# A change to a kernel

A Trainium2 kernel in raw Bass. Each change is traced through the code before it is run; then its result is given, and at the end why.

## The inputs

From the reference program:

~~~python
D_MODEL = 1024
BATCH = 1
SEQ = 512
DEPTH = 2
CHUNK = 64
Q_BLOCK = 128
N_HEADS = 8
QK_NOPE_DIM = 128
QK_ROPE_DIM = 64
V_HEAD_DIM = 128
Q_LORA_RANK = 512
KV_LORA_RANK = 256
ROPE_THETA = 10000.0
MAX_POS_OFFSET = 16384
CONV_WIDTH = 3
D_FF = ((8 * D_MODEL // 3 + 255) // 256) * 256
RMS_EPS = 1e-6
N_MLA_LAYERS = (DEPTH + 1) // 2
N_CONV_LAYERS = DEPTH // 2
MLA_IN_DIM = Q_LORA_RANK + KV_LORA_RANK + QK_ROPE_DIM
kernel_name = "hybrid_mla_shortconv_swiglu_trunk"
_drawn_inputs = setup_inputs
def setup_inputs(seed: int = 0) -> dict:
    key = jax.random.key(seed)
    ks = jax.random.split(key, 24)
    def w(k, shape, fan_in):
        return jax.random.normal(k, shape, jnp.float32) * (fan_in ** -0.5)
    def gain(k, shape):
        return 1.0 + 0.05 * jax.random.normal(k, shape, jnp.float32)
    x = jax.random.normal(ks[0], (BATCH, SEQ, D_MODEL), jnp.float32)
    offset = jax.random.randint(ks[1], (BATCH, 1), 0, MAX_POS_OFFSET, dtype=jnp.int32)
    positions = (offset + jnp.arange(SEQ, dtype=jnp.int32)[None, :]).astype(jnp.int32)
    L_a, L_b = N_MLA_LAYERS, N_CONV_LAYERS
    return {
        "x": x,
        "positions": positions,
        "mla_norm": gain(ks[2], (L_a, D_MODEL)),
        "mla_w_in": w(ks[3], (L_a, D_MODEL, MLA_IN_DIM), D_MODEL),
        "mla_g_cq": gain(ks[4], (L_a, Q_LORA_RANK)),
        "mla_g_ckv": gain(ks[5], (L_a, KV_LORA_RANK)),
        "mla_w_uq": w(ks[6], (L_a, Q_LORA_RANK, N_HEADS * (QK_NOPE_DIM + QK_ROPE_DIM)), Q_LORA_RANK),
        "mla_w_ukv": w(ks[7], (L_a, KV_LORA_RANK, N_HEADS * (QK_NOPE_DIM + V_HEAD_DIM)), KV_LORA_RANK),
        "mla_w_o": w(ks[8], (L_a, N_HEADS * V_HEAD_DIM, D_MODEL), N_HEADS * V_HEAD_DIM),
        "conv_norm": gain(ks[9], (L_b, D_MODEL)),
        "conv_w_in": w(ks[10], (L_b, D_MODEL, 3 * D_MODEL), D_MODEL),
        "conv_w": w(ks[11], (L_b, CONV_WIDTH, D_MODEL), CONV_WIDTH),
        "conv_w_out": w(ks[12], (L_b, D_MODEL, D_MODEL), D_MODEL),
        "ffn_norm": gain(ks[13], (DEPTH, D_MODEL)),
        "ffn_w_gate": w(ks[14], (DEPTH, D_MODEL, D_FF), D_MODEL),
        "ffn_w_up": w(ks[15], (DEPTH, D_MODEL, D_FF), D_MODEL),
        "ffn_w_down": w(ks[16], (DEPTH, D_FF, D_MODEL), D_FF),
        "final_norm": gain(ks[17], (D_MODEL,)),
    }
def setup_inputs(seed=0):
    import zlib
    import numpy as np
    out = dict(_drawn_inputs(seed))
    spreads = {}
    factors = {'mla_norm': 3.256,
     'mla_g_cq': 5.611,
     'mla_g_ckv': 3.639,
     'ffn_norm': 3.196,
     'conv_norm': 4.398}
    for name, (base, spread) in spreads.items():
        noise = np.random.default_rng([zlib.crc32(name.encode()), seed]).standard_normal(out[name].shape)
        drawn = base * np.exp(spread * noise) if base else spread * noise
        out[name] = __import__('jax').numpy.asarray(drawn.astype(out[name].dtype))
    for name, factor in factors.items():
        out[name] = (out[name] * factor).astype(out[name].dtype)
    return out
~~~

## The kernel

This version passes the check below. Parts that the changes do not touch are left out, as marked.

~~~python
from collections import Counter
from contextlib import ExitStack, contextmanager
import math
import numpy as np
import concourse.bass as bass
from concourse import mybir
F32 = mybir.dt.float32
F32R = mybir.dt.float32r
I32 = mybir.dt.int32
ALU = mybir.AluOpType
ACT = mybir.ActivationFunctionType
AX_X = mybir.AxisListType.X
ds = bass.ds
P = 128
SEQ = 512
TOK = SEQ // P
D = 1024
KD = D // P
HEADS, NOPE, ROPE, VDIM = 8, 128, 64, 128
QRANK, KVRANK = 512, 256
KQ, KKV = QRANK // P, KVRANK // P
D_FF = (8 * D // 3 + 255) // 256 * 256
KF = D_FF // P
CONV = 3
EPS = 1e-6
SCALE = 1.0 / math.sqrt(NOPE + ROPE)
HALF = ROPE // 2
SLOT = KD * 2 * P
# ... lines 29 to 41 left out
FREQ, SIGN, HALF_PI, HEAD_MASK = N_VEC, N_VEC + 1, N_VEC + 2, N_VEC + 3
N_COLS = N_VEC + 5
# ... lines 44 to 52 left out
K_PAIRS = KD // 2
HT = SEQ // 2
BLOCK = K_PAIRS * P
X_B11, X_B12, X_B21, X_B22, X_T1, X_T2, X_T3, X_T4, X_FORMS = range(9)
X_PAIR = X_FORMS * HT
TILE_BYTES = SEQ * 4
PHASE = 256
PLACE = 32
SUMS_AT = [0, 6 * TILE_BYTES]
FORMS_AT = 12 * TILE_BYTES + PLACE
INNER_AT = FORMS_AT + 2 * K_PAIRS * X_PAIR * 4
INNER_HI_AT = PLACE
# ... lines 65 to 70 stand in the diff
PI_BELOW = 3.1415925
# ... lines 72 to 77 stand in the diff
LATENT_BANKS, KEY_BANK, CQ_BANKS = (4, 5), 6, (1, 2, 0, 3)
W_O_BANKS, DOWN_BANKS, CONV_OUT_BANKS = ((4, 5), (2, 6)), ((4, 5), (6, 7)), ((0, 1), (2, 3))
GATE_BANK, UP_BANK = 4, 0
ROUND_USES = dict(b0=6, b1=3, b2=3, b3=3, b4=2, b5=2, b6=2, b7=4)
PROB = [[h * 1280 + x for x in (0, 128, 384, 768)] for h in range(2)]
def two_pi_parts():
    rest, parts = 2 * math.pi, []
# ... lines 85 to 90 left out
class Tally:
    def __init__(self):
        self.base, self.here, self.per, self.i = Counter(), Counter(), {}, None
    def add(self, name, k=1):
        self.here[name] += k
        return self.now(name)
    def now(self, name):
        n = self.base[name] + self.here[name]
        per = self.per.get(name, 0)
        return n if self.i is None or not per else self.i * per + n
# ... lines 101 to 115 left out
def build(nc, x, head_in, positions, weights_in, out):
    with ExitStack() as ctx:
        def sb(name, cols, dt=F32):
            return ctx.enter_context(nc.sbuf_tensor(name, [P, cols], dt))
        def sem(name):
            return ctx.enter_context(nc.semaphore(name))
# ... lines 122 to 125 left out
        vec, xT = head[:, 0:N_COLS], head[:, N_COLS:N_COLS + KD * SEQ]
        numbers = sb("numbers", 9 * TOK + 4)
        assert (nc.sbuf_base - arena_at) % PHASE == 0
        def placed(name, at, cols, dt=F32R):
            return nc.alloc_sbuf_tensor_at(name, [P, cols], dt, offset=arena_at + at)
        a_hi, a_lo = (placed(n, MIXER_IN_AT + i * KD * TILE_BYTES, KD * SEQ) for i, n in enumerate(("a_hi", "a_lo")))
        mid_hi, mid_lo = (placed(n, at, MID_TILES * SEQ) for n, at in zip(("mid_hi", "mid_lo"), MID_AT))
        oo_hi, oo_lo = (placed(n, at, HEADS * SEQ) for n, at in zip(("oo_hi", "oo_lo"), HEAD_OUT_AT))
        u_hi, u_lo = (placed(n, at, KD * SEQ) for n, at in zip(("u_hi", "u_lo"), CONV_AT))
        inner, inner_lo = placed("inner", INNER_AT, KF * SEQ, F32), placed("inner_lo", INNER_AT, KF * SEQ)
        inner_hi = placed("inner_hi", INNER_HI_AT, KF * SEQ)
        x_hi, x_lo = (placed(n, FORMS_AT + i * K_PAIRS * X_PAIR * 4, K_PAIRS * X_PAIR) for i, n in enumerate(("x_hi", "x_lo")))
# ... lines 138 to 143 stand in the diff
        block_hi, block_lo = ([t[:, i * SLOT:(i + 1) * SLOT] for t in split_slots] for i in range(2))
        w_hi, w_lo = ([t[:, PLACE // 4 + i * SLOT:PLACE // 4 + (i + 1) * SLOT] for t in split_slots] for i in range(2))
        work = sb("work", 6 * SEQ)
        cos = sb("cos", SEQ)
        rstd = sb("rstd", SEQ)
        acc = sb("acc", SEQ)
        ident, ones = sb("ident", P), sb("ones", P)
        row_max, exp_bias, row_sum, row_inv = (placed(n, SOFTMAX_AT + 32 * i, 8, F32)
                                               for i, n in enumerate(("row_max", "exp_bias", "row_sum", "row_inv")))
        (token_rms, token_sum, x_scale, x_scale2, latent_sum, latent_rms, latent_scale, query_sum, query_scale) = (
            numbers[:, k * TOK:(k + 1) * TOK] for k in range(9))
        eps, act_scratch = numbers[:, 9 * TOK:9 * TOK + 1], numbers[:, 9 * TOK + 1:9 * TOK + 2]
# ... lines 156 to 161 stand in the diff
        x_tokens = [work[:, j % 3 * D:(j % 3 + 1) * D] for j in range(TOK)]
        query_squares = [acc[:, :], sq[:, :], work[:, 3 * SEQ:4 * SEQ], work[:, 4 * SEQ:5 * SEQ]]
        def piece(t, i):
            s, c0, c1 = FIRST_PIECES[i]
            return t[s][:, c0:c1]
        def final_x(m):
            return raw[m // TOK][:, m % TOK * SEQ:(m % TOK + 1) * SEQ]
# ... lines 169 to 174 stand in the diff
        def gain(name, m):
            return vec[:, ds(m + VEC[name], 1)] if not isinstance(m, int) else vec[:, VEC[name] + m:VEC[name] + m + 1]
        SWAPPED = ((slice(0, ROPE), slice(ROPE, P)), (slice(ROPE, P), slice(0, ROPE)))
        def tap(t, m):
            return vec[:, VEC["conv_w"] + t * KD + m:VEC["conv_w"] + t * KD + m + 1]
# ... lines 180 to 191 left out
        hi_split = [sem(f"hi_split{s}") for s in range(2)]
        w_split = [sem(f"w_split{s}") for s in range(2)]
        piece_split[3], piece_split[4] = w_split
        chunk_done = [sem(f"chunk_done{s}") for s in range(2)]
        drained = [sem(f"drained{b}") for b in range(8)]
# ... lines 197 to 199 left out
        taps_started = sem("taps_started")
# ... lines 201 to 227 left out
        out_stored = sem("out_stored")
        formed = [sem(f"formed{s}") for s in range(2)]
        sums_hi = [sem(f"sums_hi{s}") for s in range(2)]
        sums_split = [sem(f"sums_split{s}") for s in range(2)]
# ... lines 232 to 237 stand in the diff
        own = sem("own")
        block = ctx.enter_context(nc.Block())
        @block.sync
        def _(sp):
            T = Tally()
            def load_x(i):
                cols = slice(N_COLS + X_PIECES[i][0] * SEQ if i else 0, N_COLS + X_PIECES[i][1] * SEQ)
                sp.dma_start(head[:, cols], head_in[:, cols]).then_inc(x_loaded[i], 16)
            def load(s, c, n=SLOT):
                wait(sp, w_split[s], T.add(f"slot{s}") - 1)
# ... lines 248 to 255 left out
            def load_piece(i):
                sl, c0, c1 = FIRST_PIECES[i]
                sp.dma_start(piece(raw, i), weights_in[sl, :, c0:c1]).then_inc(piece_loaded[i], 16)
# ... lines 259 to 293 left out
        def _(pool):
# ... lines 295 to 297 left out
            def do(instruction):
                instruction.then_inc(own, 1)
                n[0] += 1
                pool.wait_ge(own, n[0])
# ... lines 302 to 310 left out
            key, turned_key, part = tile(work, 0), tile(work, 1), tile(work, 2)
            pool.wait_ge(trig_done, 3)
            pool.wait_ge(drained[KEY_BANK], 1)
# ... lines 314 to 316 left out
            pool.tensor_tensor(turned_key, turned_key, part, ALU.add).then_inc(key_rotated, 1)
# ... lines 318 to 320 left out
            def split(s, n=SLOT):
                pool.wait_ge(hi_split[s], T.add(f"slot{s}") - 1)
                pool.tensor_tensor(w_lo[s][:, 0:n], raw[s][:, 0:n], w_hi[s][:, 0:n], ALU.subtract).then_inc(w_split[s], 1)
            T = Tally()
            T.add("slot0", 3)
            T.add("slot1", 3)
            split(0, UQ_N)
            T.add("rope")
            with T.loop(pool, PAIRS - 1, slot0=1, slot1=1, rope=1):
# ... lines 330 to 335 stand in the diff
            T = Tally()
            def open_bank(b):
                wait(pe, drained[b], T.add(f"b{b}") - 1)
            def taken(b):
                pe.wait_ge(drained[b], T.now(f"b{b}"))
            def product(o, lhs, rhs, start, stop):
                pe.matmul(o, lhs[0], rhs[0], start=start, stop=False, skip_group_check=True)
                pe.matmul(o, lhs[0], rhs[1], start=False, stop=False, skip_group_check=True)
                return pe.matmul(o, lhs[1], rhs[0], start=False, stop=stop, skip_group_check=True)
            def slot(s, c0):
# ... lines 346 to 351 left out
            def chunk(s, banks, buf, ks=range(KD), first=True, last=True, ready=None, n0=0):
                pe.wait_ge(w_split[s], T.add(f"slot{s}"))
                if first:
                    for b in banks:
                        open_bank(b)
                k_tiles(s, banks, buf, ks, first, last, ready, n0).then_inc(chunk_done[s], 1)
            def k_tiles(s, banks, buf, ks, first, last, ready=None, n0=0):
                for n, k in enumerate(ks):
                    if ready is not None and buf is X:
                        pe.wait_ge(x_split, ready + k // 2 * 2 + 1)
                    elif ready is not None:
                        pe.wait_ge(operand_ready, ready + k + 1)
                    for m, b in enumerate(banks):
                        mm = product(bank[b][:, :], slot(s, ((n0 + n) * len(banks) + m) * P), operand(buf, k),
                                     first and n == 0, last and n == len(ks) - 1)
                return mm
            def stat(b, tiles):
                if tiles:
                    pe.wait_ge(squares_added, T.add("added", tiles))
                open_bank(b)
                pe.matmul(bank[b][:, :], ones[:, :], acc[:, :], start=True, stop=True).then_inc(stat_summed, 1)
            def token_stat(b, squares):
                open_bank(b)
                for j in range(TOK):
                    mm = pe.matmul(bank[b][:, j:j + 1], squares[:, j * P:(j + 1) * P], ones[:, 0:1], start=True, stop=True)
                mm.then_inc(stat_summed, 1)
            def spread(b, diagonals):
                open_bank(b)
                for j in range(TOK):
                    pe.wait_ge(token_scales, T.add("scales"))
                    mm = pe.matmul(bank[b][:, j * P:(j + 1) * P], ones[:, :], diagonals[:, j * P:(j + 1) * P], start=True, stop=True)
# ... lines 383 to 390 left out
            for i, (k0, k1) in enumerate(((0, 1), (1, 2), (2, 4), (4, KD))):
                pe.wait_ge(piece_split[i], 1)
                mm = k_tiles(0, LATENT_BANKS, A, range(k0, k1), k0 == 0, k1 == KD, 0, n0=k0)
# ... lines 394 to 412 left out
            made = KD
            def key(s, h):
                b = K_BANKS[h]
                open_bank(b)
                for k in range(KKV):
                    mm = product(bank[b][:, :], slot(s, (k * 4 + h) * P), operand(LATENT, k), k == 0, k == KKV - 1)
# ... lines 419 to 421 left out
            def query(s, m, latents=None):
                b = Q_BANKS[m]
                open_bank(b)
                for k in range(KQ):
                    if latents is not None:
                        pe.wait_ge(drained[latents[k][0]], latents[k][1])
                    mm = product(bank[b][:, :], slot(s, (k * 3 + m) * P), operand(A, k), k == 0, k == KQ - 1)
# ... lines 429 to 472 left out
            def heads(turned, values_taken):
                for b, n in values_taken:
                    pe.wait_ge(drained[b], n)
                for h, o in enumerate(HEAD_BANKS):
# ... lines 477 to 479 left out
                    for j in range(TOK):
                        v0, p0, n = VV + (j * 2 + h) * VDIM, PT[h] + j * SEQ, SEQ - j * P
                        mm = product(bank[o][:, j * P:], tuple(t[:, v0:v0 + VDIM] for t in MID),
# ... lines 483 to 499 left out
            with T.loop(pe, PAIRS - 1, slot0=1, slot1=1, rope=1, probs=8, **ROUND_USES):
# ... lines 501 to 509 left out
                pe.wait_ge(w_split[1], T.add("slot1"))
# ... lines 511 to 517 left out
            def output(s, m, ks):
# ... lines 519 to 521 left out
                for k in ks:
                    mm = product(bank[b][:, :], slot(s, (k * 2 + m) * P), operand(HEAD_OUT, k), k == 0, k == HEADS - 1)
                return mm
            early, half = range(HEADS - 2), (HEADS - 2) // 2
            pe.wait_ge(w_split[0], T.add("slot0"))
# ... lines 527 to 530 left out
            pe.wait_ge(w_split[1], T.add("slot1"))
# ... lines 532 to 539 left out
            last_two = range(HEADS - 2, HEADS)
            output(0, 0, last_two)
            output(0, 1, last_two).then_inc(chunk_done[0], 1)
            output(1, 1, early[half:])
            output(1, 0, last_two)
# ... lines 545 to 557 stand in the diff
                for b in range(b0, b0 + 4):
                    open_bank(b)
                block_product(p, blocks, 1, X_B11, True).then_inc(product_done[1], 1)
                pe.wait_ge(sums_split[s], T.add(f"sums{s}"))
                block_product(q, block_sums, 0, X_T1, True).then_inc(product_done[5], 1)
                block_product(r, blocks, 2, X_B21, True).then_inc(product_done[2], 1)
                pe.wait_ge(product_copied, T.add("copied"))
                block_product(p, block_sums, 1, X_T2, False).then_inc(product_done[6], 1)
                pe.wait_ge(product_copied, T.add("copied"))
                block_product(q, block_sums, 2, X_B22, False).then_inc(product_done[3], 1)
                block_product(t, blocks, 3, X_T4, True)
                pe.wait_ge(product_copied, T.add("copied"))
                block_product(p, blocks, 0, X_T3, False).then_inc(chunk_done[s], 1)
            def ffn(made):
# ... lines 572 to 574 left out
                pe.wait_ge(x_split, T.add("x", 2 * K_PAIRS))
                with T.loop(pe, KF // 2 - 1, slot0=1, slot1=1, sums0=1, sums1=1, copied=6,
                            b0=1, b1=1, b2=1, b3=1, b4=1, b5=1, b6=1, b7=1):
                    winograd(0, GATE_BANK)
                    winograd(1, UP_BANK)
                with T.loop(pe, 2, slot0=3, slot1=3, b4=1, b5=1, b6=1, b7=1):
                    for c in range(6):
# ... lines 582 to 584 left out
                        else:
                            pe.wait_ge(w_split[c % 2], T.add(f"slot{c % 2}"))
                            for m, b in enumerate(banks):
                                for n, k in enumerate(ks):
                                    if c < 3 and m == 0:
                                        pe.wait_ge(operand_ready, made + k + 1)
                                    mm = product(bank[b][:, :], slot(c % 2, (n * 2 + m) * P), operand(INNER, k), False, k == KF - 1)
# ... lines 592 to 601 stand in the diff
                    chunk(s, CONV_OUT_BANKS[s], CONV_IN, ready=made)
            made += KD
            made = ffn(made)
            for j in range(TOK):
# ... lines 606 to 621 left out
        def _(act):
            T = Tally()
            def split(s, n=SLOT):
                k = T.add(f"slot{s}")
                act.wait_ge(raw_loaded[s], (k - 1) * 16)
                act.wait_ge(chunk_done[s], k - 1)
                act.activation(w_hi[s][:, 0:n], raw[s][:, 0:n], ACT.Copy).then_inc(hi_split[s], 1)
            def rms(b, width):
                act.wait_ge(stat_summed, T.add("stat"))
                act.activation(bank[b][:, :], bank[b][:, :], ACT.Sqrt, bias=eps[:, 0:1], scale=1.0 / width).then_inc(rms_done, 1)
            def token_rms_of(b, width):
                act.wait_ge(stat_summed, T.add("stat"))
                act.activation(token_rms[:, :], bank[b][:, 0:TOK], ACT.Sqrt, bias=eps[:, 0:1], scale=1.0 / width).then_inc(drained[b], 1)
            def take(dst, src, scale=1.0):
                act.activation(dst, src, ACT.Copy, scale=scale).then_inc(hi_taken, 1)
# ... lines 637 to 640 left out
            def banks_used(uses):
                for b, n in uses.items():
                    T.add(b, n)
# ... lines 644 to 793 left out
            def x_operands(k, banks, norm, split_next):
                buf, half = x_form[k % 2], X_PAIR // 2
                def part_hi(n):
                    cols = slice(k * X_PAIR + n * half, k * X_PAIR + (n + 1) * half)
# ... lines 798 to 818 left out
            def blocks_hi(s):
                k = T.add(f"slot{s}")
                act.wait_ge(formed[s], T.add(f"formed{s}"))
                act.wait_ge(chunk_done[s], k - 1)
                act.activation(block_hi[s][:, :], raw[s][:, :], ACT.Copy).then_inc(hi_split[s], 1)
            def sums_hi_of(s):
                act.activation(s_hi[s][:, :], sums, ACT.Copy).then_inc(sums_hi[s], 1)
            def copy(g, n):
                b = (GATE_BANK, UP_BANK)[g] + (n == 5)
                act.wait_ge(product_done[n], T.add(f"p{n}"))
                act.activation(copies[g][(1, 5, 6).index(n)], bank[b][:, 0:HT], ACT.Copy).then_inc(product_copied, 1)
            def copy_last(g):
                b = (GATE_BANK, UP_BANK)[g]
                act.wait_ge(drained[b + 2], T.add(f"b{b + 2}"))
                act.wait_ge(chunk_done[g], T.now(f"slot{g}"))
                act.activation(copies[g][0], bank[b][:, 0:HT], ACT.Copy).then_inc(drained[b], 1)
                T.add(f"b{b}")
# ... lines 836 to 861 left out
            def ffn(layer):
# ... lines 863 to 866 left out
                act.wait_ge(drained[1], T.add("b1"))
                for m in range(2):
                    act.activation(tile(work, 3 + m), tile(work, 3 + m), ACT.Silu).then_inc(silu_done, 1)
# ... lines 870 to 882 left out
                ready = layer * (KF - 2)
                inner_his(range(2), ready)
                copy(1, 6)
                inner_his(range(2, HELD), ready)
                copy_last(1)
                inner_his(range(HELD, 12), ready)
                split(1)
                inner_his(range(12, KF), ready)
                banks_used({f"b{b}": rest for g in (GATE_BANK, UP_BANK) for b in (g + 1, g + 3)})
# ... lines 892 to 907 stand in the diff
            act.wait_ge(token_scaled, 1)
            for j in range(TOK):
                act.wait_ge(tokens_turned, j + 1)
                act.activation(y_half(j, 1), bank[j][:, :], ACT.Copy, scale=query_scale[:, j:j + 1]).then_inc(right_ready, 1)
        @block.vector
        def _(v):
            T = Tally()
            def do(instruction):
                instruction.then_inc(step, 1)
                T.add("step")
            def settle():
                v.wait_ge(step, T.now("step"))
            def drain(b, instruction):
                instruction.then_inc(drained[b], 1)
                T.add(f"b{b}")
            def ready(instruction):
                instruction.then_inc(operand_ready, 1)
                T.add("operand")
            def all_ready():
                v.wait_ge(operand_ready, T.now("operand"))
            def landed(*banks):
                for b in banks:
                    v.wait_ge(drained[b], T.now(f"b{b}"))
            def done(s):
                v.wait_ge(chunk_done[s], T.now(f"slot{s}"))
            def split(s, n=SLOT):
                v.wait_ge(hi_split[s], T.add(f"slot{s}") - 1)
                v.tensor_tensor(w_lo[s][:, 0:n], raw[s][:, 0:n], w_hi[s][:, 0:n], ALU.subtract).then_inc(w_split[s], 1)
            def at(t, m):
                return t[:, ds(m * SEQ, SEQ)]
# ... lines 938 to 944 left out
            def clear_acc():
                wait(v, squares_added, T.now("added"))
                do(v.memset(acc[:, :], 0.0))
                settle()
# ... lines 949 to 954 left out
            def inverse_rms(b):
                v.wait_ge(rms_done, T.add("rms"))
                drain(b, v.reciprocal(rstd[:, :], bank[b][:, :]))
                landed(b)
            def scaled(m, b):
                drain(b, v.tensor_tensor(tile(work, m), bank[b][:, :], rstd[:, :], ALU.mult))
            def taken():
                v.wait_ge(hi_taken, T.add("taken"))
            def lo(dst, src, hi):
                return v.tensor_tensor(dst, src, hi, ALU.subtract)
            def rotate(dst, tmp, src, b=None):
                do(v.tensor_tensor(dst, src, cos[:, :], ALU.mult))
                for to, of in SWAPPED:
                    part = v.tensor_tensor(tmp[to, :], src[of, :], sin[of, :], ALU.mult)
# ... lines 969 to 1066 left out
            def rotary_queries():
# ... lines 1068 to 1072 left out
                for h in range(2):
                    for half in (0, ROPE):
                        own_dims, other = (slice(half + g * HALF, half + (g + 1) * HALF) for g in (h, 1 - h))
# ... lines 1076 to 1149 left out
            def add_result(b, m):
                drain(b, v.tensor_tensor(at(xT, m), bank[b][:, :], at(xT, m), ALU.add))
            def add_scaled(b, m):
                t = tile(work, b % 2)
                drain(b, v.tensor_tensor(t, bank[b][:, :], rstd[:, :], ALU.mult))
                landed(b)
                v.tensor_tensor(at(xT, m), t, at(xT, m), ALU.add).then_inc(result_added, 1)
                T.add("result")
            def added():
                v.wait_ge(result_added, T.now("result"))
# ... lines 1160 to 1164 left out
            def x_forms(k):
                buf = x_form[k % 2]
                b11, b12, b21, b22, t1, t2, t3, t4 = (buf[:, n * HT:(n + 1) * HT] for n in range(X_FORMS))
                v.wait_ge(x_scaled, T.add("scaled", 2))
                do(v.tensor_tensor(t1, b12, b11, ALU.subtract))
                do(v.tensor_tensor(t3, b22, b12, ALU.subtract))
                settle()
# ... lines 1172 to 1177 stand in the diff
                v.wait_ge(x_hi_made, T.add("x"))
                v.tensor_tensor(x_lo[:, cols], x_form[k % 2][:, own], x_hi[:, cols], ALU.subtract).then_inc(x_split, 1)
            def mixer_out(all_banks):
                for c in range(K_PAIRS):
                    banks = all_banks[c % 2]
                    done(c % 2)
                    for h, b in enumerate(banks):
                        add_result(b, 2 * c + h)
                    if c < K_PAIRS - 1:
                        split(c % 2)
                    x_rest_of(c, 0)
                    x_forms(c)
                    add_squares([tile(work, 4), tile(work, 5)])
                    if c == K_PAIRS - 1:
                        split(c % 2)
                    x_rest_of(c, 1)
            def forms(s):
                blocks = [raw[s][:, k * BLOCK:(k + 1) * BLOCK] for k in range(4)]
                s1, s2, s4 = (sums[:, k * BLOCK:(k + 1) * BLOCK] for k in range(3))
                a21, a11, a12, a22 = blocks
                v.wait_ge(raw_loaded[s], T.now(f"slot{s}") * 16)
                wait(v, sums_split[1 - s], T.now(f"sums{1 - s}"))
                do(v.tensor_tensor(s1, a21, a22, ALU.add))
                settle()
                do(v.tensor_tensor(s2, s1, a11, ALU.subtract))
                do(v.tensor_tensor(a21, a11, a21, ALU.subtract))
                settle()
                v.tensor_tensor(s4, a12, s2, ALU.subtract).then_inc(formed[s], 1)
# ... lines 1206 to 1211 stand in the diff
                forms(0)
                done(0)
                inverse_rms(4)
                scaled(3, 0)
                scaled(4, 1)
# ... lines 1217 to 1219 left out
                for b in range(2):
                    v.wait_ge(silu_done, T.add("silu"))
                    drain(2 + b, v.tensor_tensor(tile(inner, b), bank[2 + b][:, :], tile(work, 3 + b), ALU.mult))
                landed(2, 3)
            def gate_times_rms(m, banks):
                landed(*banks)
                t = tile(work, 3 + m)
                v.tensor_tensor(t, t, rstd[:, :], ALU.mult).then_inc(gate_scaled, 1)
            def top_left(g, dst):
                v.wait_ge(product_copied, T.add("copied"))
                v.wait_ge(product_done[2], T.add("p2"))
                b = (GATE_BANK, UP_BANK)[g] + 2
                drain(b, v.tensor_tensor(dst(0, 0), bank[b][:, 0:HT], copies[g][0], ALU.add))
            def top_right(g, dst):
                v.wait_ge(product_copied, T.add("copied", 2))
                v.wait_ge(product_done[3], T.add("p3"))
                b = (GATE_BANK, UP_BANK)[g] + 1
                drain(b, v.tensor_tensor(dst(0, 1), bank[b][:, 0:HT], copies[g][2], ALU.add))
            def bottom(g, dst):
                done(g)
                b = (GATE_BANK, UP_BANK)[g]
                v.wait_ge(drained[b], T.add(f"b{b}"))
                do(v.tensor_tensor(dst(1, 1), copies[g][0], copies[g][1], ALU.add))
                drain(b + 3, v.tensor_tensor(dst(1, 0), bank[b + 3][:, 0:HT], copies[g][0], ALU.add))
            def inner_product(f, m, banks):
# ... lines 1245 to 1247 left out
                v.tensor_tensor(t, t, tile(work, 3 + m), ALU.mult).then_inc(inner_ready, 1)
                T.add("inner")
            def winograd_round(f, last=False):
# ... lines 1251 to 1267 left out
                else:
                    forms(1)
                top_right(1, up_half)
                inner_product(f, 0, (UP_BANK + 1, UP_BANK + 2))
                if last:
# ... lines 1273 to 1284 stand in the diff
                    ready(lo(tile(inner_lo, m), tile(inner, m), tile(inner_hi, m)))
            def ffn(name):
                plain_round()
                with T.loop(v, KF // 2 - 2, slot0=1, slot1=1, sums0=1, sums1=1, copied=6, p2=2, p3=2, silu=2,
                            inner=2, step=8, b0=1, b1=1, b2=1, b3=1, b4=1, b5=1, b6=1, b7=1) as i:
# ... lines 1290 to 1295 left out
                def weigh(ms):
                    for m in ms:
                        v.tensor_scalar(final_x(m), tile(xT, m), gain("final_norm", m), None, ALU.mult).then_inc(weighted, 1)
                def down_round(m, last):
                    for c in range(6):
                        if c % 3 == 2:
                            pair = c // 3
                            banks, ms = DOWN_BANKS[pair], [m + (2 * pair + k) for k in range(2)]
                            v.wait_ge(tile_summed, T.add("summed"))
# ... lines 1305 to 1319 left out
                        if last and c in (2, 3):
                            v.wait_ge(w_split[c % 2], T.now(f"slot{c % 2}"))
# ... lines 1322 to 1325 left out
                if name:
                    with T.loop(v, 2, slot0=3, slot1=3, summed=2, result=4, b4=1, b5=1, b6=1, b7=1, step=4, squared=4, added=4, operand=4) as i:
                        down_round(i * 4, False)
                else:
                    down_round(0, False)
                    down_round(4, True)
# ... lines 1332 to 1371 stand in the diff
            v.reciprocal(query_scale[:, :], token_rms[:, :]).then_inc(token_scaled, 1)
            v.wait_ge(token_scaled, 1)
            for j in range(TOK):
                v.wait_ge(tokens_turned, TOK + j + 1)
                v.tensor_scalar(y_half(j, 0), bank[TOK + j][:, :], query_scale[:, j:j + 1], None, ALU.mult).then_inc(left_ready, 1)
def columns(w, cols):
    return w.reshape(-1, P, w.shape[1])[:, :, cols].transpose(1, 0, 2).reshape(P, -1)
def block_order(chunk):
    a = chunk.reshape(P, K_PAIRS, 2, 2, P)
    return np.concatenate([a[:, :, k, m].reshape(P, -1) for k, m in ((0, 1), (0, 0), (1, 0), (1, 1))], axis=1)
def weight_stream(w):
    def span(c0, n=2 * P):
        return list(range(c0, c0 + n))
# ... lines 1385 to 1391 left out
        return columns(weight, [c for at, n in parts for g in (h, h + 1) for c in span(g * sum(n for _, n in parts) + at, n)])
    queries = [pair(uq, h, ((0, NOPE), (NOPE, HALF), (NOPE + HALF, HALF))) for h in range(0, HEADS, 2)]
    latents = [pair(ukv, h, ((0, NOPE), (NOPE, VDIM))) for h in range(0, HEADS, 2)]
    for q, kv in zip(queries, latents):
        yield from (q, kv)
    for m in range(KD // 2):
        yield columns(w["mla_w_o"][0], span(m * 2 * P))
    for layer in range(2):
# ... lines 1400 to 1406 stand in the diff
            for part in ("ffn_w_gate", "ffn_w_up"):
                chunk = columns(w[part][layer], span(f * 2 * P))
                yield block_order(chunk) if f else chunk
        for m in range(KD // 2):
            for ks in DOWN_K:
                yield columns(w["ffn_w_down"][layer][ks[0] * P:(ks[-1] + 1) * P], span(m * 2 * P))
def kernel(**inputs):
# ... lines 1414 to 1417 left out
    weights = np.zeros((len(chunks), P, SLOT), np.float32)
    for c, chunk in enumerate(chunks):
# ... lines 1420 to 1439 left out
~~~

## The check

Each version is built for the chip and then run in the instruction-level simulator with its race detector on. The run must end, and the outputs must be finite and agree with the reference within bounds. A version can fail by a data race, a semaphore race, a deadlock, NaN or inf, wrong values, a read of memory that it has not written, or a refusal by the build. The simulator fills memory that was never written with NaN and refuses most reads of bytes that still belong to an earlier tile.

## Change 1, to the kernel above

~~~diff
--- before.py
+++ after.py
@@ -65,6 +65,8 @@
 HELD = 5
 MIXER_IN_AT = 2 * MID_TILES * TILE_BYTES + PLACE
 MID_AT = [i * MID_TILES * TILE_BYTES + PLACE for i in range(2)]
+TAIL_FORMS_AT = [FORMS_AT, FORMS_AT + KD * TILE_BYTES]
+MIX_AT = INNER_AT + 2 * KD * TILE_BYTES
 CONV_AT = HEAD_OUT_AT = (INNER_AT, INNER_AT + KD * TILE_BYTES)
 SIN_AT, SQ_AT, SOFTMAX_AT = (INNER_AT + (2 * KD + i) * TILE_BYTES for i in range(3))
 ARENA = INNER_AT + KF * TILE_BYTES
@@ -72,6 +74,7 @@
 ROUND = 1.5 * 2.0 ** 23
 FIRST_PIECES = ((0, 0, 256), (0, 256, 512), (0, 512, 1024), (0, 1024, 2048), (1, 0, KR_N))
 X_PIECES = ((0, 1), (1, 2), (2, 4), (4, 6), (6, KD))
+SPLITS_BETWEEN = 19
 WARM_UP = 13
 MASKED = -float(2.0 ** 93)
 Q_BANKS, K_BANKS, V_BANKS, TURNED, HEAD_BANKS = (4, 5, 6), (1, 2), (4, 5), ((7, 0, 7, 0), (7, 0, 6, 0)), (3, 7)
@@ -138,6 +141,9 @@
         s_hi, s_lo = ([placed(f"{n}{s}", SUMS_AT[s] + i * 3 * BLOCK * 4, 3 * BLOCK) for s in range(2)]
                       for i, n in enumerate(("s_hi", "s_lo")))
         x_form = [placed(f"x_form{i}", SUMS_AT[i], X_PAIR, F32) for i in range(2)]
+        conv_form = [placed(f"conv_form{i}", INNER_AT + i * X_PAIR * 4, X_PAIR, F32) for i in range(2)]
+        tail_hi, tail_lo = (placed(n, at, KD * SEQ) for n, at in zip(("tail_hi", "tail_lo"), TAIL_FORMS_AT))
+        mix = placed("mix", MIX_AT, 6 * SEQ, F32)
         sin, sq = placed("sin", SIN_AT, SEQ, F32), placed("sq", SQ_AT, SEQ, F32)
         raw = [sb(f"raw{s}", SLOT) for s in range(2)]
         split_slots = [sb(f"split{s}", 2 * SLOT + (PHASE, PLACE)[s] // 4, F32R) for s in range(2)]
@@ -156,6 +162,7 @@
         bank = [ctx.enter_context(nc.psum_tensor(f"bank{b}", [P, SEQ], F32)) for b in range(8)]
         A, MID, HEAD_OUT = (a_hi, a_lo), (mid_hi, mid_lo), (oo_hi, oo_lo)
         CONV_IN, INNER, X = (u_hi, u_lo), (inner_hi, inner_lo), (x_hi, x_lo)
+        TAIL_FORMS = (tail_hi, tail_lo)
         LATENT = tuple(t[:, CKV:CKV + KKV * SEQ] for t in HEAD_OUT)
         def tile(t, m, n=SEQ):
             return t[:, m * SEQ:m * SEQ + n]
@@ -169,6 +176,8 @@
         def y_half(j, half):
             return xT[:, j * D + half * SEQ:j * D + (half + 1) * SEQ]
         sums = work[:, 0:3 * BLOCK]
+        rstd2 = tile(work, 3)
+        mix_b, mix_y, mix_u = ([tile(mix, w + b) for b in range(2)] for w in (0, 2, 4))
         copies = [[t[:, g * HT:(g + 1) * HT] for t in (work[:, 5 * SEQ:6 * SEQ], acc, cos)] for g in range(2)]
         def gate_half(m, half):
             return work[:, (3 + m) * SEQ + half * HT:(3 + m) * SEQ + (half + 1) * HT]
@@ -232,6 +241,7 @@
         product_done = {n: sem(f"product{n}_done") for n in (1, 2, 3, 5, 6)}
         product_copied = sem("product_copied")
         x_scaled, x_formed, x_hi_made, x_split = sem("x_scaled"), sem("x_formed"), sem("x_hi_made"), sem("x_split")
+        part_summed, part_scaled, u_made = sem("part_summed"), sem("part_scaled"), sem("u_made")
         gate_scaled, result_added = sem("gate_scaled"), sem("result_added")
         inner_ready = sem("inner_ready")
         step = sem("step")
@@ -330,6 +340,22 @@
                 split(1, UKV_N)
                 pool.wait_ge(rope_ready, T.add("rope"))
                 split(0)
+            split(1)
+            T.add("slot0", SPLITS_BETWEEN)
+            T.add("slot1", SPLITS_BETWEEN)
+            def scaled(tiles, scale):
+                pool.wait_ge(part_summed, T.add("summed"))
+                for t in tiles:
+                    pool.tensor_tensor(t, t, scale, ALU.mult).then_inc(part_scaled, 1)
+            for c in range(1, 12):
+                part = c % 3
+                if part == 1 and c > 3:
+                    scaled(mix_b, rstd[:, :])
+                if part == 2 and c > 3:
+                    scaled(mix_y, rstd2)
+                if part == 0 or c == 2:
+                    T.add("summed", int(c > 2))
+                split((c + 1) % 2)
             split(1)
         @block.tensor
         def _(pe):
@@ -545,13 +571,19 @@
             output(1, 1, last_two).then_inc(chunk_done[1], 1)
             for s in range(2):
                 chunk(s, W_O_BANKS[s], HEAD_OUT)
-            def winograd(s, b0):
+            def x_block(k, form):
+                n = k * X_PAIR + form * HT
+                return tuple(t[:, n:n + HT] for t in X)
+            def conv_block(k, form):
+                buf, n = (A, form) if form < 4 else (TAIL_FORMS, form - 4)
+                return tuple(t[:, k * 2 * SEQ + n * HT:k * 2 * SEQ + (n + 1) * HT] for t in buf)
+            def winograd(s, b0, x_of=x_block):
                 p, q, r, t = b0, b0 + 1, b0 + 2, b0 + 3
                 def block_product(b, weights, block, form, start):
                     for k in range(K_PAIRS):
-                        c, n = block * BLOCK + k * P, k * X_PAIR + form * HT
-                        mm = product(bank[b][:, 0:HT], tuple(w[:, c:c + P] for w in weights),
-                                     tuple(x[:, n:n + HT] for x in X), start and k == 0, k == K_PAIRS - 1)
+                        c = block * BLOCK + k * P
+                        mm = product(bank[b][:, 0:HT], tuple(w[:, c:c + P] for w in weights), x_of(k, form),
+                                     start and k == 0, k == K_PAIRS - 1)
                     return mm
                 blocks, block_sums = (block_hi[s], block_lo[s]), (s_hi[s], s_lo[s])
                 pe.wait_ge(w_split[s], T.add(f"slot{s}"))
@@ -592,10 +624,12 @@
                                 mm.then_inc((tile_summed, chunk_done[c % 2])[m], 1)
                 return made + KF
             made = ffn(made)
-            for c in range(12):
-                chunk(c % 2, [2 * (c % 3), 2 * (c % 3) + 1], A, ready=made if c == 0 else None)
-                if c == 0:
-                    stat(6, KD)
+            chunk(0, [0, 1], A, ready=made)
+            stat(6, KD)
+            chunk(1, [2, 3], A)
+            pe.wait_ge(x_split, T.add("x", K_PAIRS))
+            for c in range(2, 12):
+                winograd(c % 2, (GATE_BANK, UP_BANK)[c % 2], conv_block)
             made += KD
             with T.loop(pe, 2, slot0=1, slot1=1, b0=1, b1=1, b2=1, b3=1):
                 for s in range(2):
@@ -892,16 +926,54 @@
                 residuals(DOWN_BANKS, 3, DOWN_AHEAD, layer == 1)
             residuals(W_O_BANKS, 1, [SLOT], norm="ffn_norm0")
             ffn(0)
-            for c in range(12):
-                if c % 3 == 2:
-                    for b in range(2):
-                        act.wait_ge(drained[4 + b], T.add(f"b{4 + b}"))
-                        act.activation(tile(work, 2 + b), tile(work, 4 + b), ACT.Copy,
-                                       scale=tap(CONV - 1, c // 3 * 2 + b)).then_inc(taps_started, 1)
-                split(c % 2)
-                if c == 0:
-                    rms(6, D)
-            banks_used(dict(b0=4, b1=4, b2=4, b3=4, b6=1))
+            def conv_scaled(k):
+                if k > 1:
+                    act.wait_ge(x_split, T.now("x") + k - 1)
+                for h in range(2):
+                    act.activation(tile(conv_form[k % 2], h), tile(xT, 2 * k + h), ACT.Copy, scale=gain("conv_norm", 2 * k + h)).then_inc(x_scaled, 1)
+                T.add("scaled", 2)
+            def conv_tail_hi(k):
+                act.wait_ge(x_formed, T.add("formed_x"))
+                act.activation(tail_hi[:, k * 2 * SEQ:(k + 1) * 2 * SEQ], conv_form[k % 2][:, 2 * SEQ:X_PAIR], ACT.Copy).then_inc(x_hi_made, 1)
+            conv_scaled(0)
+            conv_scaled(1)
+            conv_tail_hi(0)
+            conv_scaled(2)
+            conv_tail_hi(1)
+            conv_scaled(3)
+            conv_tail_hi(2)
+            conv_tail_hi(3)
+            T.add("x", K_PAIRS)
+            rms(6, D)
+            blocks_hi(0)
+            sums_hi_of(0)
+            banks_used(dict(b0=1, b1=1, b2=1, b3=1, b6=1))
+            def taps(m):
+                for b in range(2):
+                    act.wait_ge(u_made, m + b + 1)
+                    act.activation(mix_y[b], mix_u[b], ACT.Copy, scale=tap(CONV - 1, m + b)).then_inc(taps_started, 1)
+            for c in range(2, 12):
+                g, other = c % 2, 1 - c % 2
+                if c == 2:
+                    copy(g, 1)
+                    copy(g, 5)
+                if c == 11:
+                    split(other)
+                else:
+                    blocks_hi(other)
+                if c > 2:
+                    copy(g, 1)
+                if c < 11:
+                    sums_hi_of(other)
+                if c > 2:
+                    copy(g, 5)
+                if c % 3 == 0:
+                    taps(c // 3 * 2 - 2)
+                copy(g, 6)
+                copy_last(g)
+            split(1)
+            taps(KD - 2)
+            banks_used({f"b{b}": 5 for g in (GATE_BANK, UP_BANK) for b in (g + 1, g + 3)})
             residuals(CONV_OUT_BANKS, 1, [SLOT], norm="ffn_norm1")
             ffn(1)
             token_rms_of(7, D)
@@ -1172,6 +1244,21 @@
                 do(v.tensor_tensor(t2, b22, t1, ALU.subtract))
                 settle()
                 v.tensor_tensor(t4, b21, t2, ALU.subtract).then_inc(x_formed, 1)
+            def conv_forms(k):
+                b11, b12, b21, b22, t1, t2, t3, t4 = (conv_form[k % 2][:, n * HT:(n + 1) * HT] for n in range(X_FORMS))
+                v.wait_ge(x_scaled, T.add("scaled", 2))
+                if k > 1:
+                    v.wait_ge(x_split, T.now("tails"))
+                do(v.tensor_tensor(t1, b12, b11, ALU.subtract))
+                do(v.tensor_tensor(t3, b22, b12, ALU.subtract))
+                settle()
+                do(v.tensor_tensor(t2, b22, t1, ALU.subtract))
+                settle()
+                v.tensor_tensor(t4, b21, t2, ALU.subtract).then_inc(x_formed, 1)
+            def conv_tail_rest(k):
+                cols = slice(k * 2 * SEQ, (k + 1) * 2 * SEQ)
+                v.wait_ge(x_hi_made, T.add("x"))
+                v.tensor_tensor(tail_lo[:, cols], conv_form[k % 2][:, 2 * SEQ:X_PAIR], tail_hi[:, cols], ALU.subtract).then_inc(x_split, 1)
             def x_rest_of(k, n):
                 half = X_PAIR // 2
                 cols, own = slice(k * X_PAIR + n * half, k * X_PAIR + (n + 1) * half), slice(n * half, (n + 1) * half)
@@ -1206,6 +1293,8 @@
             def forms_split(s):
                 v.wait_ge(hi_split[s], T.add(f"slot{s}") - 1)
                 v.tensor_tensor(block_lo[s][:, :], raw[s][:, :], block_hi[s][:, :], ALU.subtract).then_inc(w_split[s], 1)
+                sums_rest(s)
+            def sums_rest(s):
                 v.wait_ge(sums_hi[s], T.add(f"sums{s}"))
                 v.tensor_tensor(s_lo[s][:, :], sums, s_hi[s][:, :], ALU.subtract).then_inc(sums_split[s], 1)
             def plain_round():
@@ -1273,12 +1362,12 @@
                     inner_rests(range(2, HELD))
                 bottom(1, up_half)
                 inner_product(f, 1, (UP_BANK + 3,))
-            def inner_operands(f, w):
+            def inner_operands(f, tiles):
                 for b in range(2):
-                    do(v.tensor_copy(at(u_hi, f + b), tile(work, w + b)))
+                    do(v.tensor_copy(tile(u_hi, f + b), tiles[b]))
                 settle()
                 for b in range(2):
-                    ready(lo(at(u_lo, f + b), tile(work, w + b), at(u_hi, f + b)))
+                    ready(lo(tile(u_lo, f + b), tiles[b], tile(u_hi, f + b)))
             def inner_rests(ms):
                 for m in ms:
                     taken()
@@ -1332,40 +1421,79 @@
             clear_acc()
             mixer_out(W_O_BANKS)
             ffn("conv_norm")
-            for c in range(12):
-                m, part = c // 3 * 2, c % 3
-                all_ready()
-                done(c % 2)
-                if c == 0:
-                    inverse_rms(6)
-                    clear_acc()
-                B, y, u = ([tile(work, w + b) for b in range(2)] for w in (0, 2, 4))
-                if part < 2:
-                    scaled(2 * part, 2 * part)
-                    scaled(2 * part + 1, 2 * part + 1)
-                    split(c % 2)
-                if part == 1:
-                    landed(2, 3)
-                    for b in range(2):
-                        do(v.tensor_tensor(y[b], y[b], rstd[:, :], ALU.mult))
-                    settle()
-                if part < 2:
-                    continue
+            def part_corner(g, dst):
+                done(g)
+                b = (GATE_BANK, UP_BANK)[g]
+                v.wait_ge(drained[b], T.add(f"b{b}"))
+                drain(b + 3, v.tensor_tensor(dst(1, 0), bank[b + 3][:, 0:HT], copies[g][0], ALU.add))
+                v.tensor_tensor(dst(1, 1), copies[g][0], copies[g][1], ALU.add).then_inc(part_summed, 1)
+                T.add("parts")
+            def conv_product(m):
+                v.wait_ge(part_scaled, max(0, 2 * m - 4) if m else 0)
+                v.wait_ge(part_summed, T.now("parts"))
                 for b in range(2):
-                    drain(4 + b, v.tensor_tensor(u[b], bank[4 + b][:, :], y[b], ALU.mult))
-                landed(0, 1, 4, 5)
+                    v.tensor_tensor(mix_u[b], mix_u[b], mix_y[b], ALU.mult).then_inc(u_made, 1)
+            def conv_mix(m):
+                v.wait_ge(u_made, m + 2)
                 for b in range(2):
                     v.wait_ge(taps_started, m + b + 1)
-                    do(v.scalar_tensor_tensor(y[b][:, 1:], u[b][:, 0:SEQ - 1], tap(CONV - 2, m + b), y[b][:, 1:], ALU.mult, ALU.add))
+                    do(v.scalar_tensor_tensor(mix_y[b][:, 1:], mix_u[b][:, 0:SEQ - 1], tap(CONV - 2, m + b), mix_y[b][:, 1:], ALU.mult, ALU.add))
                 settle()
                 for b in range(2):
-                    do(v.scalar_tensor_tensor(y[b][:, 2:], u[b][:, 0:SEQ - 2], tap(CONV - 3, m + b), y[b][:, 2:], ALU.mult, ALU.add))
+                    do(v.scalar_tensor_tensor(mix_y[b][:, 2:], mix_u[b][:, 0:SEQ - 2], tap(CONV - 3, m + b), mix_y[b][:, 2:], ALU.mult, ALU.add))
                 settle()
                 for b in range(2):
-                    do(v.tensor_tensor(B[b], B[b], y[b], ALU.mult))
-                settle()
-                inner_operands(m, 0)
-                split(c % 2)
+                    do(v.tensor_tensor(mix_b[b], mix_b[b], mix_y[b], ALU.mult))
+                settle()
+                inner_operands(m, mix_b)
+                all_ready()
+            forms(0)
+            conv_forms(0)
+            conv_forms(1)
+            conv_tail_rest(0)
+            T.add("tails")
+            conv_forms(2)
+            conv_tail_rest(1)
+            T.add("tails")
+            conv_forms(3)
+            conv_tail_rest(2)
+            conv_tail_rest(3)
+            done(0)
+            inverse_rms(6)
+            do(v.tensor_tensor(rstd2, rstd[:, :], rstd[:, :], ALU.mult))
+            for b in range(2):
+                drain(b, v.tensor_tensor(mix_b[b], bank[b][:, :], rstd[:, :], ALU.mult))
+            T.add("slot0")
+            sums_rest(0)
+            forms(1)
+            done(1)
+            settle()
+            for b in range(2):
+                drain(2 + b, v.tensor_tensor(mix_y[b], bank[2 + b][:, :], rstd2, ALU.mult))
+            landed(0, 1, 2, 3)
+            for c in range(2, 12):
+                g, m, part = c % 2, c // 3 * 2, c % 3
+                tiles = (mix_b, mix_y, mix_u)[part]
+                def dst(row, half):
+                    return tiles[row][:, half * HT:(half + 1) * HT]
+                T.add(f"slot{1 - g}")
+                if c < 11:
+                    sums_rest(1 - g)
+                if c < 10 and part == 0:
+                    forms(g)
+                if part == 0:
+                    conv_mix(m - 2)
+                top_left(g, dst)
+                if c < 10 and part != 0:
+                    forms(g)
+                top_right(g, dst)
+                part_corner(g, dst)
+                if part == 2:
+                    conv_product(m)
+            T.add("slot1")
+            conv_mix(KD - 2)
+            clear_acc()
+            mixer_out(CONV_OUT_BANKS)
             mixer_out(CONV_OUT_BANKS)
             ffn(None)
             v.wait_ge(drained[7], T.add("b7"))
@@ -1400,7 +1528,8 @@
         if layer == 1:
             for m in range(KD // 2):
                 for part in range(3):
-                    yield columns(w["conv_w_in"][0], span(part * D + m * 2 * P))
+                    chunk = columns(w["conv_w_in"][0], span(part * D + m * 2 * P))
+                    yield block_order(chunk) if m * 3 + part > 1 else chunk
             for m in range(KD // 2):
                 yield columns(w["conv_w_out"][0], span(m * 2 * P))
         for f in range(KF // 2):
~~~

### Trace

1. The hunks in order.
- Constants `TAIL_FORMS_AT`, `MIX_AT`, `SPLITS_BETWEEN = 19`.
- New placed tensors `conv_form` (at `INNER_AT`), `tail_hi`, `tail_lo`, `mix`; views `rstd2 = tile(work, 3)`, `mix_b`, `mix_y`, `mix_u`.
- Semaphores `part_summed`, `part_scaled`, `u_made`.
- Pool: weight splits and `scaled` calls for the conv chunks.
- PE: `winograd` takes `x_of`; conv chunks 0 and 1 stay plain, chunks 2 to 11 use `conv_block` on banks 4-7 and 0-3.
- ACT: conv loop replaced by `conv_scaled`, `conv_tail_hi`, `blocks_hi`, `copy`, `taps`.
- DVE: `conv_forms`, `conv_tail_rest`, `sums_rest`, `inner_operands` with static tiles, a new conv loop, and new lines before `ffn(None)`.
- Host: `block_order` for conv chunks from index 2.

2. Placement. `X_PAIR = 8*256 = 2048` elements, 8192 B. `FORMS_AT = 24608`; `INNER_AT = 24608 + 2*4*2048*4 = 90144`. `conv_form` spans 90144-106528, the bytes of `u_hi`. `mix` spans 122912-135200, and `ARENA = 90144 + 22*2048 = 135200`, so it ends exactly at the limit. The tails span 24608-57376. `a_hi` starts at `MIXER_IN_AT`, which rests on `MID_TILES`; that line is left out, so overlap of tails and A cannot be formed. `u_hi` is first written in `conv_mix(0)` at c=3, after `top_left` at c=2, whose products need all four `x_split` increments of `conv_tail_rest`. The last read of `conv_form` is thereby complete.

3. The tail handshake. ACT `conv_scaled(2)` waits `x_split >= x+1`, met by `conv_tail_rest(0)`, which needs `conv_tail_hi(0)`, issued earlier on ACT. `conv_scaled(3)` waits x+2, from `conv_tail_rest(1)`. No cycle arises there. In `conv_forms(2)` the wait is `T.now("tails")`, equal to 1, which `x_split` passed before layer 0's FFN. Is `t1` of buffer 0 then overwritten while `conv_tail_rest(0)` reads it? The earlier line `v.wait_ge(x_scaled, ...)` needs `conv_scaled(2)`, which itself waited for that read. The order holds through ACT.

4. Pool slot counts. Before the new code each slot has 3 plus the pair uses. Slot uses after the head: W_O 2 per slot, gate/up 11, down 12/2 = 6, total 19, which matches `SPLITS_BETWEEN`. The diff shows an added `split(1)` and the old trailing `split(1)`; the old one now ends the loop. The loop c=1..11 splits slots 0,1,0,…,0 (11 splits: conv chunks 2-11 and conv-out chunk 0), and the trailing `split(1)` is conv-out chunk 1. ACT makes the same number of hi parts: `blocks_hi(0)`, nine `blocks_hi(other)` for c=2..10, `split(0)` at c=11, `split(1)`. That is 12 against 12.

5. The Pool split writes `w_lo[s] = raw - w_hi[s]`, while ACT's `blocks_hi` writes `block_hi[s]`, and PE's `blocks` are `block_hi`/`block_lo`. `w_hi` starts `PLACE // 4 = 8` elements later than `block_hi`. So the Pool reads a shifted hi part and writes the lo part 8 elements off: `w_lo[i]` lands at 2056+i, where `block_lo` expects 2048+i. `w_hi`'s last 8 elements (2048-2055) hold older data, written earlier. The lo terms are therefore wrong for chunks 2-11: `block_lo[j] = raw[j-8] - hi[j]`, of full weight size. That gives wrong finite values at least. It also writes 2056-4103 and reads 8-2055, after `hi_split`, which followed `chunk_done`, so those accesses are ordered.

6. `part_summed` on Pool. DVE increments once per c=2..11, values 1..10. Pool's tally: c=1 none; c=2 adds `int(False) = 0`; c=3 adds 1; c=4 waits 2; c=5 waits 3; c=6 adds to 4; c=7 waits 5; c=8 waits 6; c=10 waits 8; c=11 waits 9. At c=4, value 2 is DVE's c=3, the B part: correct tiles. At c=5, value 3 is DVE's c=4, the y part. These waits can be met: Pool's c=4 wait precedes the split of chunk 5 only, and DVE's c=3 needs chunk 3.

7. `part_scaled` in `conv_product(m)`. Pool adds 2 for B and 2 for y per group, so group m=2 needs 4, m=4 needs 8, m=6 needs 12. The wait is `max(0, 2*m - 4)`: m=2 gives 0, m=4 gives 4, m=6 gives 8. Each is one group short. Does another line order it? At c=5, `part_corner` calls `done(1)` for chunk 5; PE's chunk 5 waited `w_split[1]` from Pool's c=4 split, which follows the `mix_b` scaling but precedes `scaled(mix_y, rstd2)` at Pool's c=5. DVE's c=5 waits on `sums_hi[0]` come from ACT, not Pool. ACT's `blocks_hi` and `copy` calls wait on nothing from Pool's c=5. So DVE's `mix_u[b] * mix_y[b]` reads `mix_y` unordered against Pool's write to it. This is a data race at c=5, unless the run stops earlier.

8. Earlier points. `rstd2` is written by DVE with `do`, and `forms(1)` settles it. `inverse_rms(6)` has `landed`. `forms(0)` at the start writes `sums`; `forms(1)` follows `sums_rest(0)` and waits `sums_split[0]`. `sums_hi_of(other)` on ACT reads `sums` after `blocks_hi` waited `formed`. In the loop, `forms(g)` at c=2 writes `raw[0]` in place after `raw_loaded[0]`; the load of chunk 4 waits `w_split[0]` of chunk 2, so the Pool read is complete. `forms(g)` waits `sums_split[1-g]`, just issued in the same trip.

9. `copies` use `acc` columns; `stat(6, KD)` reads `acc` on PE before the winograd products that gate `copy(g, 5)`, so that write follows the read. `top_left` at c=3 writes `mix_b` after `conv_mix(0)` with `all_ready()`. `conv_mix(0)` waits `taps_started`, from `taps(0)` at ACT's c=3, which waits `u_made` from `conv_product(0)` at c=2. `taps(0)` comes after `copy(1,5)`, which needs `sums_split[1]` of chunk 3, given at DVE's c=2. No cycle.

10. `top_left` at c=4 writes `mix_y` after `conv_mix(0)` finished on it. `top_left` at c=5 writes `mix_u`, last read in settled steps. Through c=4 no printed access is left open.

11. The DVE tail. The diff prints `+ mixer_out(CONV_OUT_BANKS)` followed by the context line `mixer_out(CONV_OUT_BANKS)`: the call runs twice. In the second, `done(0)` is met after more splits were tallied or waits for a `chunk_done` of a later FFN chunk; `split` waits `hi_split`, and `x_forms` waits `x_scaled` for 8 increments that ACT's single `residuals(CONV_OUT_BANKS, ...)` never gives. ACT's `ffn(1)` in turn waits on DVE. That is a certain deadlock, located after the conv loop.

12. Also before that: `T.add("slot1")` precedes `mixer_out`; slot 0 was added at c=11. `done(0)` then names conv-out chunk 0, which is consistent.

13. Ranking. The wrong lo parts (step 5) show only at the final comparison, which the deadlock of step 11 prevents. The deadlock is certain on every schedule but sits after chunk 11 and the conv-out. The missing order of step 7 is met at chunk 5, earlier in execution: no chain of waits joins Pool's write of `mix_y` and DVE's read, whichever runs first, so the detector should flag it independent of timing. The forecast is a data race on `mix_y`, with the deadlock as the next candidate.

Verdict before the run: it fails with a data race (chance of passing: 1 in 100).

### Result

The version failed with a data race.

~~~text
RaceCondition: Single-core race (core 0)
READ(mix_72) without proper synchronization with prior op WRITE(mix_72) which is Pool instruction #30, but this READ is only synchronized with Pool instructions through #29.
Prior Instruction I-445 :  PL TensorTensor wait:S[part_summed]>=3 out=[dt.float32@mix_72_set+1024:[[3072, 128], [1, 512]]] in=[dt.float32@mix_72_set+1024:[[3072, 128], [1, 512]], dt.float32@work_set+1536:[[3072, 128], [1, 512]]] op=AluOpType.mult  update:S[part_scaled]++1
Current Instruction I-6124 : DVE TensorTensor wait:S[part_summed]>=4 out=[dt.float32@mix_72_set+2048:[[3072, 128], [1, 512]]] in=[dt.float32@mix_72_set+2048:[[3072, 128], [1, 512]], dt.float32@mix_72_set+1024:[[3072, 128], [1, 512]]] op=AluOpType.mult  update:S[u_made]++1
~~~

## Trying a fix

Step 7 found it: Pool #30 scales `mix_y[0]` at `c=5` (`part_summed>=3`), while DVE's `conv_product(2)` reads it behind `part_summed>=4` only. The product needs `part_scaled` at `2 * m`. Steps 5 and 11 name two further faults, mended too.

~~~diff
--- before.py
+++ after.py
@@ -348,4 +348,7 @@
                 for t in tiles:
                     pool.tensor_tensor(t, t, scale, ALU.mult).then_inc(part_scaled, 1)
+            def blocks_rest(s):
+                pool.wait_ge(hi_split[s], T.add(f"slot{s}") - 1)
+                pool.tensor_tensor(block_lo[s][:, :], raw[s][:, :], block_hi[s][:, :], ALU.subtract).then_inc(w_split[s], 1)
             for c in range(1, 12):
                 part = c % 3
@@ -356,5 +359,5 @@
                 if part == 0 or c == 2:
                     T.add("summed", int(c > 2))
-                split((c + 1) % 2)
+                (blocks_rest if c < 11 else split)((c + 1) % 2)
             split(1)
         @block.tensor
@@ -1430,5 +1433,5 @@
                 T.add("parts")
             def conv_product(m):
-                v.wait_ge(part_scaled, max(0, 2 * m - 4) if m else 0)
+                v.wait_ge(part_scaled, 2 * m)
                 v.wait_ge(part_summed, T.now("parts"))
                 for b in range(2):
@@ -1494,5 +1497,4 @@
             conv_mix(KD - 2)
             clear_acc()
-            mixer_out(CONV_OUT_BANKS)
             mixer_out(CONV_OUT_BANKS)
             ffn(None)
~~~

The groups `m = 2, 4, 6` now wait for 4, 8 and 12 increments, which Pool gives at `c = 5, 8, 11` after DVE's preceding part, so no cycle arises. Pool forms `block_lo` from `block_hi` for chunks 2 to 11 and keeps `split` for the conv-out chunks. One `mixer_out` matches PE and ACT. The main remaining risk is a tally in the left-out `residuals` or loading lines, moderate beside the counts that agree. Chance of passing: 82 in 100.

The patched version passed the check.

The run confirms that the patched version passes the check; it was not run on a chip. The wait at `2 * m` cures the race. It stands before both products, although the first reads only `mix_y[0]`, which is ready at `2 * m - 1`. The `blocks_rest` and single `mixer_out` hunks were not tested alone. The old wait for `part_scaled` at 0 orders nothing, and the chain through chunk 5 ends at Pool's split at `c=4`, so the message has Pool synchronized only through #29. The wait on `T.now("tails")` is a stale count to tidy; ACT supplies that order.

## Why change 1 failed

The count rules: Pool adds 2 to `part_scaled` for `mix_b` and 2 for `mix_y` per group from m = 2, so a product that reads the scaled `mix_y` of group m needs `2 * m`. At m = 0 DVE scales `mix_y` itself. Before the change DVE multiplied `y` by `rstd` itself and settled.

The Trainium skill, "Trainium Architecture — The Big Picture", states that engines synchronize only through semaphores. On a chip DVE could therefore multiply by unscaled `mix_y`; how often the timing allows it is not run.

The trace in hindsight. Step 7 decided it, and the message confirms step 6's `part_summed>=3` at c = 5.

One phrase in step 6 is wrong: "precedes the split of chunk 5 only". That wait also holds back every later Pool split; the conclusion stands.

The first result settles step 10 for the checker: nothing was flagged before c = 5. The wrong values of step 5 and the deadlock of step 11 were not run by themselves; the patched version has neither fault and passes. Step 4's total of 19 stands, but its parts are wrong. It omits conv chunks 0 and 1, one per slot, which precede the loop's first split (chunk 2). With them the sum is 19 only if Pool's full-width `split(0)` and `split(1)` before the gap are the first W_O chunk of each slot: 1 + 11 + 6 + 1 = 19. Step 11 rested on the left-out `residuals`.

To carry over. When a step on a tile that is reused over trips moves to another engine, tabulate the producer's semaphore total per trip against the consumer's wait formula. Then check at which producer instruction any indirect chain of waits ends.
